# A change to a kernel

A Trainium2 kernel in Tile for eight cores. Each change is traced through the code before it is run; then its result is given, and at the end why.

## The inputs

From the reference program:

~~~python
D_MODEL = 2048
BATCH = 1
SEQ = 256
DEPTH = 1
CHUNK = 64
Q_BLOCK = 128
SB_HEAD_DIM = 128
SB_WIDTH = D_MODEL // 4
SB_HEADS = SB_WIDTH // SB_HEAD_DIM
FOX_HEAD_DIM = 128
FOX_WIDTH = D_MODEL // 4
FOX_HEADS = FOX_WIDTH // FOX_HEAD_DIM
RWKV_HEAD_DIM = 64
RWKV_WIDTH = D_MODEL // 2
RWKV_HEADS = RWKV_WIDTH // RWKV_HEAD_DIM
DECAY_LORA = 64
AAA_LORA = 64
GATE_LORA = 160
RWKV_IN = 3 * RWKV_WIDTH + DECAY_LORA + AAA_LORA + GATE_LORA
N_BRANCHES = 3
N_IN = 3 * SB_WIDTH + 3 * FOX_WIDTH + FOX_HEADS + RWKV_IN + N_BRANCHES * D_MODEL
D_FF = 4 * D_MODEL
RMS_EPS = 1e-6
RWKV_GN_EPS = 64e-5
kernel_name = 'hybrid_sb_fox_rwkv7_block'
_drawn_inputs = setup_float32
def setup_float32(seed: int = 0) -> dict:
    key = jax.random.key(0)
    ks = jax.random.split(key, 24)
    L, D = DEPTH, D_MODEL
    def nrm(k, shape, scale):
        return jax.random.normal(k, shape, jnp.float32) * scale
    return {
        'x': nrm(ks[0], (BATCH, SEQ, D), 1.0),
        'norm_mix_pre': 1.0 + nrm(ks[1], (L, D), 0.05),
        'norm_mix_post': 1.0 + nrm(ks[2], (L, D), 0.05),
        'norm_mlp_pre': 1.0 + nrm(ks[3], (L, D), 0.05),
        'norm_mlp_post': 1.0 + nrm(ks[4], (L, D), 0.05),
        'w_in': nrm(ks[5], (L, D, N_IN), D ** -0.5),
        'b_forget': 1.0 + nrm(ks[6], (L, FOX_HEADS), 0.5),
        'rwkv_mu': jax.random.uniform(ks[7], (L, RWKV_IN), jnp.float32),
        'rwkv_w0': nrm(ks[8], (L, RWKV_WIDTH), 0.5),
        'rwkv_w_up': nrm(ks[9], (L, DECAY_LORA, RWKV_WIDTH), 0.5 * DECAY_LORA ** -0.5),
        'rwkv_a0': nrm(ks[10], (L, RWKV_WIDTH), 0.1),
        'rwkv_a_up': nrm(ks[11], (L, AAA_LORA, RWKV_WIDTH), 0.5 * AAA_LORA ** -0.5),
        'rwkv_g_up': nrm(ks[12], (L, GATE_LORA, RWKV_WIDTH), GATE_LORA ** -0.5),
        'rwkv_k_k': 0.85 + nrm(ks[13], (L, RWKV_WIDTH), 0.05),
        'rwkv_k_a': 1.0 + nrm(ks[14], (L, RWKV_WIDTH), 0.05),
        'rwkv_r_k': nrm(ks[15], (L, RWKV_HEADS, RWKV_HEAD_DIM), 0.1),
        'rwkv_ln_w': 1.0 + nrm(ks[16], (L, RWKV_WIDTH), 0.05),
        'rwkv_ln_b': nrm(ks[17], (L, RWKV_WIDTH), 0.01),
        'w_branch_a': nrm(ks[18], (L, SB_WIDTH, D), SB_WIDTH ** -0.5),
        'w_branch_b': nrm(ks[19], (L, FOX_WIDTH, D), FOX_WIDTH ** -0.5),
        'w_branch_c': nrm(ks[20], (L, RWKV_WIDTH, D), RWKV_WIDTH ** -0.5),
        'w_out': nrm(ks[21], (L, D, D), D ** -0.5),
        'w_mlp_up': nrm(ks[22], (L, D, D_FF), D ** -0.5),
        'w_mlp_down': nrm(ks[23], (L, D_FF, D), D_FF ** -0.5),
    }
def setup_float32(seed=0):
    import zlib
    import numpy as np
    out = dict(_drawn_inputs(seed))
    spreads = {}
    factors = {'rwkv_k_k': 52.361, 'rwkv_ln_w': 2.799, 'rwkv_ln_b': 25.048}
    for name, (base, spread) in spreads.items():
        noise = np.random.default_rng([zlib.crc32(name.encode()), seed]).standard_normal(out[name].shape)
        drawn = base * np.exp(spread * noise) if base else spread * noise
        out[name] = __import__('jax').numpy.asarray(drawn.astype(out[name].dtype))
    for name, factor in factors.items():
        out[name] = (out[name] * factor).astype(out[name].dtype)
    return out
def setup_inputs():
    return {k: jnp.asarray(v).astype(jnp.bfloat16) for k, v in setup_float32(0).items()}
~~~

## The kernel

This version passes the check below. Parts that the changes do not touch are left out, as marked.

~~~python
import numpy as np
import concourse.bass as bass
from concourse import mybir
BF = mybir.dt.bfloat16
F32 = mybir.dt.float32
AF = mybir.ActivationFunctionType
OP = mybir.AluOpType
GROUPS = [list(range(8))]
D = 2048
EXPS = float(np.exp(-0.5))
LN2 = float(np.log(2.0))
def input_shard_spec():
    c = ("core_a", "core_b", "hbm")
    return {
        "rwkv_w0": (None, c), "rwkv_a0": (None, c), "rwkv_k_k": (None, c), "rwkv_k_a": (None, c),
        "rwkv_ln_w": (None, c), "rwkv_ln_b": (None, c), "rwkv_r_k": (None, c, None),
        "rwkv_w_up": (None, None, c), "rwkv_a_up": (None, None, c), "rwkv_g_up": (None, None, c),
        "w_branch_a": (None, None, c), "w_branch_b": (None, None, c), "w_branch_c": (None, None, c),
        "w_out": (None, c, None), "w_mlp_up": (None, None, c), "w_mlp_down": (None, c, None),
    }
def _constants():
    import ml_dtypes
    k = np.arange(128)
    j = np.arange(64)
    bf = {}
# ... lines 26 to 31 left out
    two = lambda m: np.concatenate([m, m], axis=0)
    bf["kmask"] = two(np.concatenate([strict, incl], axis=1))
    bf["nincl"] = two(-incl)
    for lv in range(6):
        b = 1 << lv
        blk = j // b
        m = ((blk[:, None] // 2 == blk[None, :] // 2) & (blk[:, None] == blk[None, :] + 1)).astype(np.float64)
        bf["lt%d" % lv] = two(-m.T)
    bf["sl"] = two(strict.T)
    bf["eye2"] = two(np.eye(64))
    sel8 = np.zeros((128, 128))
    for q in range(8):
# ... lines 44 to 70 left out
def kernel(tc, ins, outs):
    nc = tc.nc
    V, S, G, T = nc.vector, nc.scalar, nc.gpsimd, nc.tensor
# ... lines 74 to 81 left out
    tpid = nc.tensor.partition_id()
    SYNC = mybir.DependencyInfo(mybir.DependencyClass.Sync, mybir.DependencyReason.DATA)
    NOSYNC = mybir.DependencyInfo(mybir.DependencyClass.NoSync, mybir.DependencyReason.DATA)
    def after(inst, prev, info=NOSYNC):
        tc.add_manual_dep(inst.ins, prev.ins.name, info, reason="order")
        return inst
    from contextlib import ExitStack
    with ExitStack() as st:
        wp = st.enter_context(tc.sbuf_pool(name="wp", bufs=1))
        ap_ = st.enter_context(tc.sbuf_pool(name="act", bufs=1))
        wk = st.enter_context(tc.sbuf_pool(name="wk", bufs=2))
        mm = st.enter_context(tc.psum_pool(name="mm", bufs=2))
        ch = st.enter_context(tc.psum_pool(name="ch", bufs=4))
        at = st.enter_context(tc.psum_pool(name="at", bufs=2))
        def t1(shape, dt, name, tag=None):
            return ap_.tile(shape, dt, name=name, tag=tag or name)
        def psum(pool, shape, dt, tag):
            return pool.tile(shape, dt, name=tag, tag=tag)
        def MM(o=F32, w=512):
            return psum(mm, [128, w], o, "mm")
        def CH(o=F32, w=512):
            return psum(ch, [128, w], o, "ch")
        def AT(o=F32, w=512):
            return psum(at, [128, w], o, "at")
        bulks = []
        hold = [None]
        def bulk(dst, src):
            d = nc.sync.dma_start(out=dst, in_=src)
            if len(bulks) >= 5:
                after(d, bulks[-5], SYNC)
            bulks.append(d)
            return d
        def bulks_k(dst, src, n, step):
            for q in range(0, n, step):
                bulk(dst[:, q:q + step], src[:, q:q + step])
        def small(dst, src):
            return nc.sync.dma_start(out=dst, in_=src)
        xt = [t1([128, D], BF, "xt%d" % h) for h in range(2)]
        for h in range(2):
# ... lines 121 to 126 left out
        prow2 = t1([16, 128], BF, "prow2")
        S.dma_start(out=cb[:, 0:128], in_=bft[:, 0:128])
        S.dma_start(out=prow[:], in_=ins["norm_mix_pre"][0].rearrange("(k p) -> k p", p=128))
        PC = {}
        mu = ins["rwkv_mu"]
        G.dma_start(out=prow2[0:3, :], in_=mu[0, 0:3072].rearrange("(i f) -> i f", i=3)[:, bass.ds(gpid * 128, 128)])
        G.dma_start(out=prow2[3:5, :], in_=mu[0, 3072:3328].rearrange("(k p) -> k p", p=128))
        G.dma_start(out=prow2[5:6, 0:32], in_=mu[:, 3328:3360])
        G.dma_start(out=prow2[5:6, 32:128], in_=mu[:, 3072:3168])
        for i, nme in enumerate(["mu_r", "mu_k", "mu_v", "mu_wa", "mu_g0", "mu_g1"]):
            PC[nme] = 16 + i
        r = 6
        for nme in ["rwkv_w0", "rwkv_a0", "rwkv_k_k", "rwkv_k_a"]:
# ... lines 140 to 143 left out
        G.dma_start(out=cb[:, 128:], in_=bft[:, 128:])
        def C(name):
            o, w = off[name]
            return cb[:, o:o + w]
        def CF(name):
            o, w = foff[name]
            return cf[:, o:o + w]
        w_inr = w_in.rearrange("(k p) f -> p k f", p=128)
        wl = wp.tile([128, 2, 292], BF, name="wl")
# ... lines 153 to 155 left out
        wra = [wp.tile([128, 2, 16, 128], BF, name="wra%d" % i, tag="wd%d" % i) for i in range(3)]
        wsl = [wra[i // 2][:, i % 2] for i in range(6)]
        WK, WR, WV, WQA, WKA, WVA = wsl
        def ldw(dst, c0):
            bulks_k(dst, w_inr[:, :, bass.ds(c0, 128)], 16, 4)
        ldw(WK, pid * 128 + 4100)
        wup = wp.tile([128, 128], BF, name="wup")
        gup0 = wp.tile([128, 128], BF, name="gup0")
        gup1 = wp.tile([32, 128], BF, name="gup1")
# ... lines 165 to 167 left out
        small(gup0[:], ins["rwkv_g_up"][0, 0:128])
        small(gup1[:], ins["rwkv_g_up"][0, 128:160])
        ldw(WV, pid * 128 + 5124)
        for nme in ["rwkv_ln_w", "rwkv_ln_b"]:
            small(prow2[r:r + 1, :], ins[nme][:, :])
            PC[nme] = 16 + r
            r += 1
        small(prow2[r:r + 1, :], ins["rwkv_r_k"][:, :, :].rearrange("o a b -> o (a b)"))
        PC["r_k"] = 16 + r
        r += 1
        selc = t1([128, 3], F32, "selc")
        bfb = t1([128, 1], BF, "bfb")
        small(selc[:], selt[bass.ds(pid, 1)].rearrange("o p c -> (o p) c"))
# ... lines 181 to 185 left out
        wg = [wp.tile([128, 16, 256], BF, name="wg%d" % i, tag="wd3" if i == 0 else "wg%d" % i) for i in range(3)]
        for i in range(3):
            bulks_k(wg[i], w_inr[:, :, bass.ds(pid * 256 + 6436 + 2048 * i, 256)], 16, 4)
        wba = wp.tile([128, 4, 256], BF, name="wba")
        wbb = wp.tile([128, 4, 256], BF, name="wbb")
        wbc = wp.tile([128, 8, 256], BF, name="wbc")
# ... lines 192 to 195 left out
        for i, nme in enumerate(["norm_mix_post", "norm_mlp_pre", "norm_mlp_post"]):
            small(grow[:, i], ins[nme][0].rearrange("(q f) -> q f", q=8))
        wo = wp.tile([128, 2, D], BF, name="wo")
# ... lines 199 to 203 left out
        for q in range(8):
            small(xres[q * 16:(q + 1) * 16],
                  x[0].rearrange("(h t) f -> t h f", h=2)[bass.ds(pid * 16, 16), :, q * 256:(q + 1) * 256])
        wu = wp.tile([128, 16, 1024], BF, name="wu")
        bulks_k(wu, ins["w_mlp_up"][0].rearrange("(k p) f -> p k f", p=128), 16, 1)
        wdr = ins["w_mlp_down"][0].rearrange("(k p) f -> p k f", p=128)
        ident = C("ident")
        SET6, SET0 = "natural_log_exp_and_others", "exp_and_others"
        S.preload_act_table_set(SET6)
# ... lines 213 to 218 left out
        onesb = t1([128, 128], F32, "onesb")
        V.memset(onesb[:], 1.0)
        pv = t1([128, 32], F32, "pv")
# ... lines 222 to 226 left out
        uT = t1([128, 16, 256], BF, "uT")
# ... lines 228 to 241 left out
        RB = t1([128, 256], F32, "RB")
        prb = AT()
        for h in range(2):
            dg = wk.tile([128, 128], F32, name="dg", tag="dg")
            G.tensor_tensor(dg[:], ident, rstd[:, h:h + 1].to_broadcast([128, 128]), OP.mult)
            T.matmul(prb[:, h * 128:h * 128 + 128], onesb[:], dg[:], start=True, stop=True)
        S.activation(RB[:], prb[:, 0:256], AF.Copy)
        pp2 = AT(BF, 1024)
        T.transpose(pp2[:, 0:r], prow2[0:r, :], ident[0:r, 0:r])
        V.tensor_copy(pv[:, 16:16 + r], pp2[:, 0:r])
        om = t1([128, 32], F32, "om")
        V.tensor_scalar(om[:, 16:16 + r], pv[:, 16:16 + r], -1.0, 1.0, OP.mult, OP.add)
        def P(name):
            return pv[:, PC[name]:PC[name] + 1]
        def OM(name):
            return om[:, PC[name]:PC[name] + 1]
        hv = t1([128, 4], F32, "hv")
        V.tensor_scalar(hv[:, 0:2], pv[:, PC["rwkv_w0"]:PC["rwkv_w0"] + 2], 0.5, None, OP.mult)
        V.tensor_scalar(hv[:, 2:3], P("rwkv_k_a"), 0.5, None, OP.mult)
        V.tensor_scalar(hv[:, 3:4], P("rwkv_k_a"), -0.5, 1.0, OP.mult, OP.add)
        def exchange(dst, src, **kw):
            with tc.collective(replica_groups=GROUPS, shared_outs=[dst], sems=1) as cc:
                (rs,) = cc.sems
                inc = cc.remote_dma_broadcast_einops(dst, src, remote_sem=rs, **kw)
                cc.wait_inc(rs, inc, acquire=[dst])
        plA, plB = CH(), CH()
        for b, (o, c0, m) in enumerate([(plA[:, 0:256], 0, 128), (plA[:, 256:512], 128, 128), (plB[0:36, 0:256], 256, 36)]):
            for k in range(2):
                T.matmul(o, wl[:, k, c0:c0 + m], uT[:, bass.ds(tpid * 2 + k, 1), :].rearrange("p o t -> p (o t)"),
                         start=k == 0, stop=k == 1)
        V.tensor_tensor(lpart[0:36, 2], plB[0:36, 0:256], RB[0:36], OP.mult)
        V.tensor_tensor(lpart[:, 0:2], plA[:].rearrange("p (b n) -> p b n", b=2),
                        RB[:].unsqueeze(1).to_broadcast([128, 2, 256]), OP.mult)
        lrecv = t1([128, 768], BF, "lrecv", "za")
        exchange(lrecv[:], lpart[:].rearrange("p b t -> p (b t)"), rearrange="R (S i) f -> S (R i) f", sizes=dict(i=16))
        psA, psB_ = CH(), CH()
        T.matmul(psA[0:16, :], C("g16"), lrecv[:, 0:512], start=True, stop=True)
        T.matmul(psB_[0:16, 0:256], C("g16"), lrecv[:, 512:768], start=True, stop=True)
        lsum = t1([16, 768], BF, "lsum")
        V.tensor_copy(lsum[:, 0:512], psA[0:16, :])
        S.activation(lsum[:, 512:768], psB_[0:16, 0:256], AF.Copy)
        lf = t1([128, 3, 256], BF, "lf")
        exchange(lf[:].rearrange("p b t -> p (b t)"), lsum[:], repeat="R i f -> S (R i) f")
        def proj(o, w, c0, m, n0=0, n1=256):
            for k in range(16):
                T.matmul(o, w[:, k, c0:c0 + m], uT[:, k, n0:n1], start=k == 0, stop=k == 15)
        def shifted(w, mu_, outt, nm):
            ps = MM()
            zr = t1([128, 257], BF, "zr" + nm)
            G.memset(zr[:, 0:1], 0.0)
            proj(ps[:, 0:256], w, 0, 128)
            V.tensor_tensor(zr[:, 1:257], ps[:, 0:256], RB[:], OP.mult)
            tmp = wk.tile([128, 256], BF, name="shtmp", tag="shtmp")
            V.tensor_scalar(tmp[:], zr[:, 1:257], OM(mu_), None, OP.mult)
            V.scalar_tensor_tensor(outt[:], zr[:, 0:256], P(mu_), tmp[:], OP.mult, OP.add)
        kx = t1([128, 256], BF, "kx")
        rx = t1([128, 256], BF, "rx")
        vx = t1([128, 256], BF, "vx")
        shifted(WK, "mu_k", kx, "k")
        ksq = t1([128, 256], BF, "ksq")
        S.activation(ksq[:], kx[:], AF.Square, scale=P("rwkv_k_k"))
        pn = CH()
        T.matmul(pn[:, 0:256], C("blk"), ksq[:], start=True, stop=True)
# ... lines 305 to 309 left out
        V.scalar_tensor_tensor(kk[:], kx[:], P("rwkv_k_k"), rn[:], OP.mult, OP.mult)
        kkh = t1([128, 256], BF, "kkh")
        V.tensor_scalar(kkh[:], kk[:], 0.5, None, OP.mult)
        shifted(WR, "mu_r", rx, "r")
        shifted(WV, "mu_v", vx, "v")
        pre0 = after(S.preload_act_table_set(SET0), lastln)
        zs = t1([128, 3, 256], BF, "zs")
        for b, (m, mu_) in enumerate([(128, "mu_wa"), (128, "mu_g0"), (32, "mu_g1")]):
# ... lines 318 to 334 left out
        dd = t1([128, 4, 65], F32, "dd")
# ... lines 336 to 345 left out
        gam = t1([128, 3], F32, "gam")
# ... lines 347 to 350 left out
        exps = []
        def actE(*a, **k):
            i = after(S.activation(*a, **k), pre6)
            exps.append(i)
            return i
# ... lines 356 to 362 left out
        ar = t1([128, 4, 128], BF, "ar")
        V.tensor_tensor(ar[:, :, 0:64], c4(kk[:]), ee[:, :, 0:64], OP.mult)
        bt = t1([128, 4, 64], BF, "bt")
        V.tensor_tensor(bt[:], c4(kka[:]), en[:], OP.mult)
        V.tensor_tensor(ar[:, :, 64:128], c4(rx[:]), ee[:, :, 1:65], OP.mult)
        kt = t1([128, 4, 64], BF, "kt")
        V.tensor_tensor(kt[:], c4(k2[:]), en[:], OP.mult)
        def hs(h):
            return slice(64 * h, 64 * h + 64)
        bc4 = lambda m: m.unsqueeze(1).to_broadcast([128, 4, m.shape[-1]])
        v3 = lambda p: p[:, 0:256].rearrange("p (c n) -> p c n", c=4)
        v4 = lambda p: p[:].rearrange("p (c n) -> p c n", c=4)
        def pairs(o, lhs, rhs, extra=None):
            for c in range(4):
                for h in range(2):
                    if extra is not None:
                        T.matmul(o[hs(h), c], ident[hs(h), hs(h)], extra[hs(h), c], start=True, stop=False)
                    T.matmul(o[hs(h), c], lhs[hs(h), c], rhs[hs(h), c], start=extra is None, stop=True)
        psB3 = v4(CH())
        pairs(psB3, bt, ar)
        psL3 = v3(CH())
        pairs(psL3, ar[:, :, 0:64], bt)
        NE = wk.tile([128, 4, 64], BF, name="NE", tag="NE")
        V.tensor_tensor(NE[:], psB3[:, :, 0:64], bc4(C("lt0")), OP.mult)
        A = wk.tile([128, 4, 64], BF, name="A", tag="A")
        V.tensor_tensor(A[:], psL3, bc4(C("sl")), OP.mult)
        V.tensor_tensor(A[:], A[:], bc4(C("eye2")), OP.add)
        Cm = wk.tile([128, 4, 64], BF, name="Cm", tag="Cm")
        V.tensor_tensor(Cm[:], psB3[:, :, 0:64], bc4(C("kmask")[:, 0:64]), OP.mult)
        V.tensor_tensor(Cm[:], Cm[:], bc4(C("eye2")), OP.add)
        BB = t1([128, 4, 128], BF, "BB")
        V.tensor_tensor(BB[:, :, 64:128], psB3[:, :, 64:128], bc4(C("nincl")), OP.mult)
        psK3 = v4(CH())
        pairs(psK3, kt, ar)
        KM = t1([128, 4, 128], BF, "KM")
        V.tensor_tensor(KM[:], psK3, bc4(C("kmask")), OP.mult)
        ptk = CH(BF, 1024)
        ptk4 = ptk[:].rearrange("p (s c n) -> p s c n", s=4, c=4)
        vx3 = c4(vx[:])
        for si, src in enumerate([vx3, kt, bt, ar]):
            for c in range(4):
                for h in range(2):
                    s_ = src[hs(h), c, 0:64]
                    T.transpose(ptk4[hs(h), si, c], s_, ident[hs(h), hs(h)])
        vk = t1([128, 2, 4, 64], BF, "vk")
        S.activation(vk[:], ptk4[:, 0:2], AF.Copy)
        Y = wk.tile([128, 4, 128], BF, name="Yr", tag="Yr")
        S.activation(Y[:, :, 0:64], ptk4[:, 3], AF.Copy)
        S.activation(BB[:, :, 0:64], ptk4[:, 2], AF.Copy, scale=-1.0)
        vtok, ktok = vk[:, 0], vk[:, 1]
        pX = v3(CH())
        pairs(pX, KM[:, :, 0:64], vtok)
        S.activation(Y[:, :, 64:128], pX, AF.Copy)
        for lv in range(6):
            if lv < 5:
                pC = v3(CH())
                pairs(pC, A, NE, extra=Cm)
            if lv < 4:
                pA = v3(CH())
                pairs(pA, NE, A, extra=A)
            pY_ = v4(CH())
            pairs(pY_, NE, Y, extra=Y)
            if lv < 5:
                NEn = wk.tile([128, 4, 64], BF, name="NE", tag="NE")
                V.tensor_tensor(NEn[:], pC, bc4(C("lt%d" % (lv + 1))), OP.mult)
            if lv < 4:
                An = wk.tile([128, 4, 64], BF, name="A", tag="A")
                V.tensor_copy(An[:], pA)
                Cn = wk.tile([128, 4, 64], BF, name="Cm", tag="Cm")
                S.activation(Cn[:], pC, AF.Copy)
            Yn = wk.tile([128, 4, 128], BF, name="Yr", tag="Yr") if lv < 5 else t1([128, 4, 128], BF, "TAX")
            S.activation(Yn[:], pY_, AF.Copy)
            if lv < 5:
                NE = NEn
            if lv < 4:
                A, Cm = An, Cn
            Y = Yn
        TAX = Y
        pMR3 = v4(CH())
        pairs(pMR3, TAX[:, :, 0:64], BB)
        MT = t1([128, 4, 64], BF, "MT")
        V.tensor_copy(MT[:], pMR3[:, :, 0:64])
        RT = t1([128, 4, 64], BF, "RT")
        V.tensor_tensor(RT[:], pMR3[:, :, 64:128], ar[:, :, 64:128], OP.add)
        ST = [None]
        for c in range(3):
            pS = CH()
            for h in range(2):
                o = pS[hs(h), 0:64]
                T.matmul(o, ktok[hs(h), c], vtok[hs(h), c], start=True, stop=False)
                T.matmul(o, BB[hs(h), c, 0:64], TAX[hs(h), c, 64:128], start=False, stop=c == 0)
                if c > 0:
                    T.matmul(o, ident[hs(h), hs(h)], ST[c][hs(h)], start=False, stop=False)
                    T.matmul(o, MT[hs(h), c], ST[c][hs(h)], start=False, stop=True)
            s_ = t1([128, 64], BF, "ST%d" % (c + 1))
            V.tensor_scalar(s_[:], pS[:, 0:64], gam[:, c:c + 1], None, OP.mult)
            ST.append(s_)
        V.tensor_scalar(zs[:, 1], zs[:, 1], 0.5, 0.5, OP.mult, OP.add)
        V.tensor_scalar(zs[0:32, 2], zs[0:32, 2], 0.5, 0.5, OP.mult, OP.add)
        pg = CH()
# ... lines 463 to 467 left out
        V.scalar_tensor_tensor(rk[:], rx[:], P("r_k"), k2[:], OP.mult, OP.mult)
        pbon = CH()
        T.matmul(pbon[:, 0:256], C("blk"), rk[:], start=True, stop=True)
        bon = t1([128, 256], F32, "bon")
        V.tensor_tensor(bon[:], pbon[:, 0:256], vx[:], OP.mult)
        V.tensor_scalar(bon[:], bon[:], P("rwkv_ln_b"), None, OP.add)
        yl = [t1([128, 128], BF, "yl%d" % h) for h in range(2)]
        ya = t1([128, 256], BF, "ya")
        for hf in range(2):
            pY = CH()
            for ci in range(2):
                c = hf * 2 + ci
# ... lines 480 to 485 left out
            bs = wk.tile([128, 2, 6], F32, name="bs", tag="bs")
            bm = wk.tile([128, 2, 2], F32, name="bm", tag="bm")
            for ci in range(2):
                V.bn_stats(bs[:, ci], pY[:, ci * 64:ci * 64 + 64])
                V.bn_aggr(bm[:, ci], bs[:, ci])
            gr = wk.tile([128, 2], F32, name="gr", tag="gr")
            actE(gr[:], bm[:, :, 1], AF.Ln, bias=epst[:, 1:2])
            actE(gr[:], gr[:], AF.Exp, scale=-0.5)
            yn = wk.tile([128, 2, 64], BF, name="yn", tag="yn")
# ... lines 495 to 501 left out
            yt = wk.tile([128, 128], F32, name="yt", tag="yt")
            sl = slice(hf * 128, hf * 128 + 128)
            V.scalar_tensor_tensor(yt[:], pyt[:, 0:128], P("rwkv_ln_w"), bon[:, sl], OP.mult, OP.add)
            V.tensor_tensor(yl[hf][:], yt[:], gg[:, sl], OP.mult)
        qT = t1([128, 256], BF, "qT")
        kT = t1([128, 256], BF, "kT")
        va = t1([128, 2, 128], BF, "va")
        pq = MM()
# ... lines 510 to 597 left out
        py = AT()
# ... lines 599 to 602 left out
        T.matmul(py[:, 128:256], va[:, 0], pT_[:, 1], start=False, stop=False)
        T.matmul(py[:, 128:256], va[:, 1], pT_[:, 2], start=False, stop=True)
        V.tensor_copy(ya[:], py[:, 0:256])
        gpre = t1([128, 2, 2, 3, 128], BF, "gpre")
        gts = gpre
        for b in range(3):
            for m in range(2):
                pg_ = MM()
                proj(pg_[:, 0:256], wg[b], m * 128, 128)
                V.tensor_tensor(gpre[:, :, m, b], pg_[:, 0:256].rearrange("p (h t) -> p h t", h=2),
                                RB[:].rearrange("p (h t) -> p h t", h=2), OP.mult)
        prg = S.preload_act_table_set(SET0)
        for e_ in exps:
            after(prg, e_)
        for h in range(2):
            lastg = after(S.activation(gts[:, h], gpre[:, h], AF.Tanh, scale=0.5), prg)
        prn = after(S.preload_act_table_set(SET6), lastg)
        gn = t1([128, 3, 256], F32, "gn")
        for i in range(3):
            pgn = AT()
# ... lines 623 to 629 left out
        mT = [t1([128, 2, 128], BF, "mT%d" % h) for h in range(2)]
        recv = [t1([128, 8, 256], BF, "recv%d" % h) for h in range(2)]
        def rows_out(h, lhs, nk, w, dst, name, sc):
            part = t1([128, D], BF, name, "part%d" % h)
            last = []
            for cb_ in range(4):
                po = MM()
                for k in range(nk):
                    i = T.matmul(po[:], lhs(k), w(k)[:, cb_ * 512:cb_ * 512 + 512], start=k == 0, stop=k == nk - 1)
                last.append(i)
                if cb_ % 2 == 0:
                    V.tensor_scalar(part[:, cb_ * 512:cb_ * 512 + 512], po[:], sc, None, OP.mult)
                else:
                    S.activation(part[:, cb_ * 512:cb_ * 512 + 512], po[:], AF.Copy, scale=sc)
            exchange(dst[:], part[:], rearrange="R (S i) (q f) -> S (q i) R f", sizes=dict(q=8, i=16))
            return last
        def reduce(rcv, order):
            pr = AT()
            for rr in range(8):
                i = T.matmul(pr[:, 0:256], ident, rcv[:, rr], start=rr == 0, stop=rr == 7)
                if rr == 0 and order is not None:
                    after(i, order)
            return pr
        def rms(src, scr):
            ss = wk.tile([128, 1], F32, name="ss", tag="ss")
            S.activation(scr[:], src, AF.Square, accum_out=ss[:])
            pg2 = AT()
            T.matmul(pg2[:, 0:1], CF("gsum"), ss[:], start=True, stop=True)
            rs_ = wk.tile([128, 1], F32, name="rs_", tag="rs_")
            after(S.activation(rs_[:], pg2[:, 0:1], AF.Ln, scale=1.0 / D, bias=epst[:, 0:1]), prn)
            S.activation(rs_[:], rs_[:], AF.Exp, scale=-0.5)
            return rs_
        pab = []
        for m in range(2):
# ... lines 664 to 668 left out
            for k in range(4):
                T.matmul(p2[:, 1], wbb[:, k, cs_], eva[:, 4 + k], start=k == 0, stop=k == 3)
            pab.append(p2)
        gab = [t1([128, 2, 128], F32, "gab%d" % h, ["rn", "sw"][h]) for h in range(2)]
        for h in range(2):
            for m in range(2):
                gm = t1([128, 2, 128], F32, "gm", "RB")
                V.scalar_tensor_tensor(gm[:], gts[:, h, m, 0:2], 1.0, pab[m][:, :, h * 128:h * 128 + 128], OP.add, OP.mult)
                V.tensor_tensor(gab[h][:, m], gm[:, 0], gm[:, 1], OP.add)
        order = []
        for h in range(2):
            pc = CH()
            pc2 = pc[:, 0:256].rearrange("p (m n) -> p m n", m=2)
            for m in range(2):
                for k in range(8):
                    T.matmul(pc2[:, m], wbc[:, k, m * 128:m * 128 + 128], evc[h][:, k], start=k == 0, stop=k == 7)
            gc = t1([128, 2, 128], F32, "gc", "ones")
            V.scalar_tensor_tensor(gc[:], gts[:, h, :, 2], 1.0, pc2, OP.add, OP.mult)
            V.tensor_tensor(mT[h][:], gc[:], gab[h][:], OP.add)
            order = rows_out(h, lambda k: mT[h][:, k], 2, lambda k: wo[:, k], recv[h], "pto%d" % h, 0.5)
        x2 = [t1([128, 256], F32, "x2%d" % h, ["dd", "cs"][h]) for h in range(2)]
        hT = [t1([128, 8, 2, 8, 16], BF, "hT%d" % h, "xt%d" % h) for h in range(2)]
        for h in range(2):
# ... lines 692 to 697 left out
            hh = wk.tile([128, 256], BF, name="hh", tag="hh")
# ... lines 699 to 702 left out
            hl = t1([128, 256], BF, "hl%d" % h)
            V.tensor_copy(hl[:], pht[:, 0:256])
            exchange(hT[h][:].rearrange("p r c q i -> p r (c q i)"), hl[:], repeat="R p f -> S p R f")
        hid = [t1([128, 8, 128], BF, "hid%d" % h, ["lf", "hid1"][h]) for h in range(2)]
        for h in range(2):
            for fg in range(2):
                pu = MM()
# ... lines 710 to 714 left out
                            T.matmul(pu[:, f * 128:f * 128 + 128], wu[:, k, ff * 128:ff * 128 + 128],
                                     hT[h][:, :, c, q, :], start=k == 0, stop=k == 15)
                rl = wk.tile([128, 512], BF, name="rl", tag="rl")
                S.activation(rl[:], pu[:], AF.Relu)
                V.tensor_tensor(hid[h][:, fg * 4:fg * 4 + 4], rl[:].rearrange("p (f t) -> p f t", f=4),
                                rl[:].rearrange("p (f t) -> p f t", f=4), OP.mult)
        wd = [wp.tile([128, 2, D], BF, name="wdn%d" % i, tag="wd%d" % i) for i in range(4)]
        for i in range(4):
            bulks_k(wd[i], wdr[:, 2 * i:2 * i + 2], 2, 1)
        recv2 = [t1([128, 8, 256], BF, "recv2%d" % h, "recv%d" % h) for h in range(2)]
        for h in range(2):
            order = rows_out(h, lambda k: hid[h][:, k], 8, lambda k: wd[k // 2][:, k % 2], recv2[h], "dpart%d" % h, 1.0)
        for h in range(2):
            pr = reduce(recv2[h], order[1] if h == 0 else order[3])
            scr = t1([128, 256], F32, "scr", "lb")
# ... lines 730 to 738 left out
~~~

## The check

Each version is built for the chip and then run in the instruction-level simulator with its race detector on. The run must end, and the outputs must be finite and agree with the reference within bounds. A version can fail by a data race, a semaphore race, a deadlock, NaN or inf, wrong values, a read of memory that it has not written, or a refusal by the build. The simulator fills memory that was never written with NaN and refuses most reads of bytes that still belong to an earlier tile. Tile gives a tile its slot at its first write; tiles of one tag take their slots in the order in which the code first writes them, while other ready work may be reordered; a deadlock over slots is found when the kernel is built.

## Change 1, to the kernel above

~~~diff
--- before.py
+++ after.py
@@ -36,7 +36,7 @@
         b = 1 << lv
         blk = j // b
         m = ((blk[:, None] // 2 == blk[None, :] // 2) & (blk[:, None] == blk[None, :] + 1)).astype(np.float64)
-        bf["lt%d" % lv] = two(-m.T)
+        bf["lt%d" % lv] = two((np.eye(64) if lv else 0) - m.T)
     bf["sl"] = two(strict.T)
     bf["eye2"] = two(np.eye(64))
     sel8 = np.zeros((128, 128))
@@ -104,16 +104,17 @@
         def AT(o=F32, w=512):
             return psum(at, [128, w], o, "at")
         bulks = []
-        hold = [None]
-        def bulk(dst, src):
+        def bulk(dst, src, depth=5, gate=None):
             d = nc.sync.dma_start(out=dst, in_=src)
-            if len(bulks) >= 5:
-                after(d, bulks[-5], SYNC)
+            if gate is not None:
+                after(d, gate, SYNC)
+            if len(bulks) >= depth:
+                after(d, bulks[-depth], SYNC)
             bulks.append(d)
             return d
-        def bulks_k(dst, src, n, step):
+        def bulks_k(dst, src, n, step, depth=5, gate=None):
             for q in range(0, n, step):
-                bulk(dst[:, q:q + step], src[:, q:q + step])
+                bulk(dst[:, q:q + step], src[:, q:q + step], depth, gate)
         def small(dst, src):
             return nc.sync.dma_start(out=dst, in_=src)
         xt = [t1([128, D], BF, "xt%d" % h) for h in range(2)]
@@ -127,6 +128,11 @@
         prow2 = t1([16, 128], BF, "prow2")
         S.dma_start(out=cb[:, 0:128], in_=bft[:, 0:128])
         S.dma_start(out=prow[:], in_=ins["norm_mix_pre"][0].rearrange("(k p) -> k p", p=128))
+        warm = t1([128, 512], BF, "warm", "hid1")
+        V.memset(warm[:], 0.0)
+        pwm = MM()
+        for i in range(9):
+            T.matmul(pwm[:], warm[:, 0:128], warm[:], start=True, stop=True)
         PC = {}
         mu = ins["rwkv_mu"]
         G.dma_start(out=prow2[0:3, :], in_=mu[0, 0:3072].rearrange("(i f) -> i f", i=3)[:, bass.ds(gpid * 128, 128)])
@@ -168,13 +174,12 @@
         small(gup0[:], ins["rwkv_g_up"][0, 0:128])
         small(gup1[:], ins["rwkv_g_up"][0, 128:160])
         ldw(WV, pid * 128 + 5124)
-        for nme in ["rwkv_ln_w", "rwkv_ln_b"]:
-            small(prow2[r:r + 1, :], ins[nme][:, :])
-            PC[nme] = 16 + r
-            r += 1
-        small(prow2[r:r + 1, :], ins["rwkv_r_k"][:, :, :].rearrange("o a b -> o (a b)"))
-        PC["r_k"] = 16 + r
-        r += 1
+        prow3 = t1([3, 128], BF, "prow3")
+        for i, nme in enumerate(["rwkv_ln_w", "rwkv_ln_b"]):
+            small(prow3[i:i + 1, :], ins[nme][:, :])
+            PC[nme] = 16 + r + i
+        small(prow3[2:3, :], ins["rwkv_r_k"][:, :, :].rearrange("o a b -> o (a b)"))
+        PC["r_k"] = 18 + r
         selc = t1([128, 3], F32, "selc")
         bfb = t1([128, 1], BF, "bfb")
         small(selc[:], selt[bass.ds(pid, 1)].rearrange("o p c -> (o p) c"))
@@ -205,7 +210,7 @@
             small(xres[q * 16:(q + 1) * 16],
                   x[0].rearrange("(h t) f -> t h f", h=2)[bass.ds(pid * 16, 16), :, q * 256:(q + 1) * 256])
         wu = wp.tile([128, 16, 1024], BF, name="wu")
-        bulks_k(wu, ins["w_mlp_up"][0].rearrange("(k p) f -> p k f", p=128), 16, 1)
+        bulks_k(wu, ins["w_mlp_up"][0].rearrange("(k p) f -> p k f", p=128), 16, 1, 3)
         wdr = ins["w_mlp_down"][0].rearrange("(k p) f -> p k f", p=128)
         ident = C("ident")
         SET6, SET0 = "natural_log_exp_and_others", "exp_and_others"
@@ -244,10 +249,10 @@
         for h in range(2):
             dg = wk.tile([128, 128], F32, name="dg", tag="dg")
             G.tensor_tensor(dg[:], ident, rstd[:, h:h + 1].to_broadcast([128, 128]), OP.mult)
-            T.matmul(prb[:, h * 128:h * 128 + 128], onesb[:], dg[:], start=True, stop=True)
+            prbm = T.matmul(prb[:, h * 128:h * 128 + 128], onesb[:], dg[:], start=True, stop=True)
         S.activation(RB[:], prb[:, 0:256], AF.Copy)
         pp2 = AT(BF, 1024)
-        T.transpose(pp2[:, 0:r], prow2[0:r, :], ident[0:r, 0:r])
+        ppt = T.transpose(pp2[:, 0:r], prow2[0:r, :], ident[0:r, 0:r])
         V.tensor_copy(pv[:, 16:16 + r], pp2[:, 0:r])
         om = t1([128, 32], F32, "om")
         V.tensor_scalar(om[:, 16:16 + r], pv[:, 16:16 + r], -1.0, 1.0, OP.mult, OP.add)
@@ -267,37 +272,43 @@
         plA, plB = CH(), CH()
         for b, (o, c0, m) in enumerate([(plA[:, 0:256], 0, 128), (plA[:, 256:512], 128, 128), (plB[0:36, 0:256], 256, 36)]):
             for k in range(2):
-                T.matmul(o, wl[:, k, c0:c0 + m], uT[:, bass.ds(tpid * 2 + k, 1), :].rearrange("p o t -> p (o t)"),
-                         start=k == 0, stop=k == 1)
+                plm = T.matmul(o, wl[:, k, c0:c0 + m], uT[:, bass.ds(tpid * 2 + k, 1), :].rearrange("p o t -> p (o t)"),
+                               start=k == 0, stop=k == 1)
+                if b == 0 and k == 0:
+                    after(plm, prbm)
         V.tensor_tensor(lpart[0:36, 2], plB[0:36, 0:256], RB[0:36], OP.mult)
         V.tensor_tensor(lpart[:, 0:2], plA[:].rearrange("p (b n) -> p b n", b=2),
                         RB[:].unsqueeze(1).to_broadcast([128, 2, 256]), OP.mult)
         lrecv = t1([128, 768], BF, "lrecv", "za")
         exchange(lrecv[:], lpart[:].rearrange("p b t -> p (b t)"), rearrange="R (S i) f -> S (R i) f", sizes=dict(i=16))
         psA, psB_ = CH(), CH()
-        T.matmul(psA[0:16, :], C("g16"), lrecv[:, 0:512], start=True, stop=True)
-        T.matmul(psB_[0:16, 0:256], C("g16"), lrecv[:, 512:768], start=True, stop=True)
+        g16a = T.matmul(psA[0:16, :], C("g16"), lrecv[:, 0:512], start=True, stop=True)
+        g16m = T.matmul(psB_[0:16, 0:256], C("g16"), lrecv[:, 512:768], start=True, stop=True)
         lsum = t1([16, 768], BF, "lsum")
         V.tensor_copy(lsum[:, 0:512], psA[0:16, :])
         S.activation(lsum[:, 512:768], psB_[0:16, 0:256], AF.Copy)
         lf = t1([128, 3, 256], BF, "lf")
         exchange(lf[:].rearrange("p b t -> p (b t)"), lsum[:], repeat="R i f -> S (R i) f")
         def proj(o, w, c0, m, n0=0, n1=256):
+            r_ = []
             for k in range(16):
-                T.matmul(o, w[:, k, c0:c0 + m], uT[:, k, n0:n1], start=k == 0, stop=k == 15)
+                r_.append(T.matmul(o, w[:, k, c0:c0 + m], uT[:, k, n0:n1], start=k == 0, stop=k == 15))
+            return r_
         def shifted(w, mu_, outt, nm):
             ps = MM()
             zr = t1([128, 257], BF, "zr" + nm)
             G.memset(zr[:, 0:1], 0.0)
-            proj(ps[:, 0:256], w, 0, 128)
+            mms = proj(ps[:, 0:256], w, 0, 128)
             V.tensor_tensor(zr[:, 1:257], ps[:, 0:256], RB[:], OP.mult)
             tmp = wk.tile([128, 256], BF, name="shtmp", tag="shtmp")
             V.tensor_scalar(tmp[:], zr[:, 1:257], OM(mu_), None, OP.mult)
             V.scalar_tensor_tensor(outt[:], zr[:, 0:256], P(mu_), tmp[:], OP.mult, OP.add)
+            return mms
         kx = t1([128, 256], BF, "kx")
         rx = t1([128, 256], BF, "rx")
         vx = t1([128, 256], BF, "vx")
-        shifted(WK, "mu_k", kx, "k")
+        mk = shifted(WK, "mu_k", kx, "k")
+        after(mk[8], plm)
         ksq = t1([128, 256], BF, "ksq")
         S.activation(ksq[:], kx[:], AF.Square, scale=P("rwkv_k_k"))
         pn = CH()
@@ -310,8 +321,15 @@
         V.scalar_tensor_tensor(kk[:], kx[:], P("rwkv_k_k"), rn[:], OP.mult, OP.mult)
         kkh = t1([128, 256], BF, "kkh")
         V.tensor_scalar(kkh[:], kk[:], 0.5, None, OP.mult)
-        shifted(WR, "mu_r", rx, "r")
-        shifted(WV, "mu_v", vx, "v")
+        mr = shifted(WR, "mu_r", rx, "r")
+        after(mr[0], mk[15])
+        after(g16a, mr[7])
+        after(mr[8], g16m)
+        mv_ = shifted(WV, "mu_v", vx, "v")
+        after(mv_[0], mr[15])
+        pp3 = AT(BF, 1024)
+        T.transpose(pp3[:, 0:3], prow3[:], ident[0:3, 0:3])
+        V.tensor_copy(pv[:, 16 + r:19 + r], pp3[:, 0:3])
         pre0 = after(S.preload_act_table_set(SET0), lastln)
         zs = t1([128, 3, 256], BF, "zs")
         for b, (m, mu_) in enumerate([(128, "mu_wa"), (128, "mu_g0"), (32, "mu_g1")]):
@@ -382,61 +400,75 @@
         pairs(psB3, bt, ar)
         psL3 = v3(CH())
         pairs(psL3, ar[:, :, 0:64], bt)
+        psK3 = v4(CH())
+        pairs(psK3, kt, ar)
         NE = wk.tile([128, 4, 64], BF, name="NE", tag="NE")
         V.tensor_tensor(NE[:], psB3[:, :, 0:64], bc4(C("lt0")), OP.mult)
         A = wk.tile([128, 4, 64], BF, name="A", tag="A")
         V.tensor_tensor(A[:], psL3, bc4(C("sl")), OP.mult)
-        V.tensor_tensor(A[:], A[:], bc4(C("eye2")), OP.add)
+        G.tensor_tensor(A[:], A[:], bc4(C("eye2")), OP.add)
         Cm = wk.tile([128, 4, 64], BF, name="Cm", tag="Cm")
         V.tensor_tensor(Cm[:], psB3[:, :, 0:64], bc4(C("kmask")[:, 0:64]), OP.mult)
         V.tensor_tensor(Cm[:], Cm[:], bc4(C("eye2")), OP.add)
+        KM = t1([128, 4, 128], BF, "KM")
+        V.tensor_tensor(KM[:, :, 0:64], psK3[:, :, 0:64], bc4(C("kmask")[:, 0:64]), OP.mult)
         BB = t1([128, 4, 128], BF, "BB")
-        V.tensor_tensor(BB[:, :, 64:128], psB3[:, :, 64:128], bc4(C("nincl")), OP.mult)
-        psK3 = v4(CH())
-        pairs(psK3, kt, ar)
-        KM = t1([128, 4, 128], BF, "KM")
-        V.tensor_tensor(KM[:], psK3, bc4(C("kmask")), OP.mult)
+        bbt = t1([128, 4, 64], BF, "bbt")
+        S.activation(bbt[:], psB3[:, :, 64:128], AF.Copy)
+        kmt = t1([128, 4, 64], BF, "kmt")
+        S.activation(kmt[:], psK3[:, :, 64:128], AF.Copy)
+        G.tensor_tensor(BB[:, :, 64:128], bbt[:], bc4(C("nincl")), OP.mult)
+        G.tensor_tensor(KM[:, :, 64:128], kmt[:], bc4(C("kmask")[:, 64:128]), OP.mult)
+        def elim(lv, NE, A, Cm):
+            ex = lv == 0
+            NEn = An = Cn = None
+            if lv < 5:
+                pC = v3(CH())
+                pairs(pC, A, NE, extra=Cm if ex else None)
+                NEn = wk.tile([128, 4, 64], BF, name="NE%d" % lv, tag="NE")
+                V.tensor_tensor(NEn[:], pC, bc4(C("lt%d" % (lv + 1))), OP.mult)
+            if lv < 4:
+                pA = v3(CH())
+                pairs(pA, NE, A, extra=A if ex else None)
+                An = wk.tile([128, 4, 64], BF, name="A", tag="A")
+                V.tensor_copy(An[:], pA)
+                Cn = wk.tile([128, 4, 64], BF, name="Cm", tag="Cm")
+                if lv % 2:
+                    V.tensor_copy(Cn[:], pC)
+                else:
+                    S.activation(Cn[:], pC, AF.Copy)
+            return NEn, An, Cn
+        def elimY(lv, NE, Y):
+            pY_ = v4(CH())
+            pairs(pY_, NE, Y, extra=Y if lv == 0 else None)
+            Yn = wk.tile([128, 4, 128], BF, name="Yr", tag="Yr") if lv < 5 else t1([128, 4, 128], BF, "TAX")
+            S.activation(Yn[:], pY_, AF.Copy)
+            return Yn
+        NE1, A, Cm = elim(0, NE, A, Cm)
         ptk = CH(BF, 1024)
         ptk4 = ptk[:].rearrange("p (s c n) -> p s c n", s=4, c=4)
         vx3 = c4(vx[:])
-        for si, src in enumerate([vx3, kt, bt, ar]):
+        for si, src in enumerate([vx3, ar, kt, bt]):
             for c in range(4):
                 for h in range(2):
                     s_ = src[hs(h), c, 0:64]
                     T.transpose(ptk4[hs(h), si, c], s_, ident[hs(h), hs(h)])
         vk = t1([128, 2, 4, 64], BF, "vk")
-        S.activation(vk[:], ptk4[:, 0:2], AF.Copy)
+        vtok, ktok = vk[:, 0], vk[:, 1]
         Y = wk.tile([128, 4, 128], BF, name="Yr", tag="Yr")
-        S.activation(Y[:, :, 0:64], ptk4[:, 3], AF.Copy)
-        S.activation(BB[:, :, 0:64], ptk4[:, 2], AF.Copy, scale=-1.0)
-        vtok, ktok = vk[:, 0], vk[:, 1]
+        S.activation(vk[:, 0], ptk4[:, 0], AF.Copy)
+        S.activation(Y[:, :, 0:64], ptk4[:, 1], AF.Copy)
         pX = v3(CH())
         pairs(pX, KM[:, :, 0:64], vtok)
         S.activation(Y[:, :, 64:128], pX, AF.Copy)
-        for lv in range(6):
-            if lv < 5:
-                pC = v3(CH())
-                pairs(pC, A, NE, extra=Cm)
-            if lv < 4:
-                pA = v3(CH())
-                pairs(pA, NE, A, extra=A)
-            pY_ = v4(CH())
-            pairs(pY_, NE, Y, extra=Y)
-            if lv < 5:
-                NEn = wk.tile([128, 4, 64], BF, name="NE", tag="NE")
-                V.tensor_tensor(NEn[:], pC, bc4(C("lt%d" % (lv + 1))), OP.mult)
-            if lv < 4:
-                An = wk.tile([128, 4, 64], BF, name="A", tag="A")
-                V.tensor_copy(An[:], pA)
-                Cn = wk.tile([128, 4, 64], BF, name="Cm", tag="Cm")
-                S.activation(Cn[:], pC, AF.Copy)
-            Yn = wk.tile([128, 4, 128], BF, name="Yr", tag="Yr") if lv < 5 else t1([128, 4, 128], BF, "TAX")
-            S.activation(Yn[:], pY_, AF.Copy)
-            if lv < 5:
-                NE = NEn
-            if lv < 4:
-                A, Cm = An, Cn
-            Y = Yn
+        Y = elimY(0, NE, Y)
+        NE = NE1
+        S.activation(BB[:, :, 0:64], ptk4[:, 3], AF.Copy, scale=-1.0)
+        S.activation(vk[:, 1], ptk4[:, 2], AF.Copy)
+        for lv in range(1, 6):
+            NEn, A, Cm = elim(lv, NE, A, Cm)
+            Y = elimY(lv, NE, Y)
+            NE = NEn
         TAX = Y
         pMR3 = v4(CH())
         pairs(pMR3, TAX[:, :, 0:64], BB)
@@ -444,19 +476,6 @@
         V.tensor_copy(MT[:], pMR3[:, :, 0:64])
         RT = t1([128, 4, 64], BF, "RT")
         V.tensor_tensor(RT[:], pMR3[:, :, 64:128], ar[:, :, 64:128], OP.add)
-        ST = [None]
-        for c in range(3):
-            pS = CH()
-            for h in range(2):
-                o = pS[hs(h), 0:64]
-                T.matmul(o, ktok[hs(h), c], vtok[hs(h), c], start=True, stop=False)
-                T.matmul(o, BB[hs(h), c, 0:64], TAX[hs(h), c, 64:128], start=False, stop=c == 0)
-                if c > 0:
-                    T.matmul(o, ident[hs(h), hs(h)], ST[c][hs(h)], start=False, stop=False)
-                    T.matmul(o, MT[hs(h), c], ST[c][hs(h)], start=False, stop=True)
-            s_ = t1([128, 64], BF, "ST%d" % (c + 1))
-            V.tensor_scalar(s_[:], pS[:, 0:64], gam[:, c:c + 1], None, OP.mult)
-            ST.append(s_)
         V.tensor_scalar(zs[:, 1], zs[:, 1], 0.5, 0.5, OP.mult, OP.add)
         V.tensor_scalar(zs[0:32, 2], zs[0:32, 2], 0.5, 0.5, OP.mult, OP.add)
         pg = CH()
@@ -471,9 +490,23 @@
         bon = t1([128, 256], F32, "bon")
         V.tensor_tensor(bon[:], pbon[:, 0:256], vx[:], OP.mult)
         V.tensor_scalar(bon[:], bon[:], P("rwkv_ln_b"), None, OP.add)
+        ST = [None]
+        def state(c):
+            pS = CH()
+            for h in range(2):
+                o = pS[hs(h), 0:64]
+                T.matmul(o, ktok[hs(h), c], vtok[hs(h), c], start=True, stop=False)
+                if c > 0:
+                    T.matmul(o, ident[hs(h), hs(h)], ST[c][hs(h)], start=False, stop=False)
+                T.matmul(o, BB[hs(h), c, 0:64], TAX[hs(h), c, 64:128], start=False, stop=c == 0)
+                if c > 0:
+                    T.matmul(o, MT[hs(h), c], ST[c][hs(h)], start=False, stop=True)
+            s_ = t1([128, 64], BF, "ST%d" % (c + 1))
+            V.tensor_scalar(s_[:], pS[:, 0:64], gam[:, c:c + 1], None, OP.mult)
+            ST.append(s_)
         yl = [t1([128, 128], BF, "yl%d" % h) for h in range(2)]
         ya = t1([128, 256], BF, "ya")
-        for hf in range(2):
+        def yout(hf):
             pY = CH()
             for ci in range(2):
                 c = hf * 2 + ci
@@ -487,6 +520,7 @@
             bm = wk.tile([128, 2, 2], F32, name="bm", tag="bm")
             for ci in range(2):
                 V.bn_stats(bs[:, ci], pY[:, ci * 64:ci * 64 + 64])
+            for ci in range(2):
                 V.bn_aggr(bm[:, ci], bs[:, ci])
             gr = wk.tile([128, 2], F32, name="gr", tag="gr")
             actE(gr[:], bm[:, :, 1], AF.Ln, bias=epst[:, 1:2])
@@ -503,6 +537,11 @@
             sl = slice(hf * 128, hf * 128 + 128)
             V.scalar_tensor_tensor(yt[:], pyt[:, 0:128], P("rwkv_ln_w"), bon[:, sl], OP.mult, OP.add)
             V.tensor_tensor(yl[hf][:], yt[:], gg[:, sl], OP.mult)
+        state(0)
+        yout(0)
+        state(1)
+        state(2)
+        yout(1)
         qT = t1([128, 256], BF, "qT")
         kT = t1([128, 256], BF, "kT")
         va = t1([128, 2, 128], BF, "va")
@@ -603,20 +642,21 @@
         T.matmul(py[:, 128:256], va[:, 0], pT_[:, 1], start=False, stop=False)
         T.matmul(py[:, 128:256], va[:, 1], pT_[:, 2], start=False, stop=True)
         V.tensor_copy(ya[:], py[:, 0:256])
-        gpre = t1([128, 2, 2, 3, 128], BF, "gpre")
-        gts = gpre
-        for b in range(3):
+        gts = t1([128, 2, 2, 3, 128], BF, "gpre")
+        lastg = []
+        def gates(h):
+            sl = slice(h * 128, h * 128 + 128)
             for m in range(2):
                 pg_ = MM()
-                proj(pg_[:, 0:256], wg[b], m * 128, 128)
-                V.tensor_tensor(gpre[:, :, m, b], pg_[:, 0:256].rearrange("p (h t) -> p h t", h=2),
-                                RB[:].rearrange("p (h t) -> p h t", h=2), OP.mult)
+                g3 = pg_[:, 0:384].rearrange("p (b n) -> p b n", b=3)
+                for b in range(3):
+                    proj(g3[:, b], wg[b], m * 128, 128, h * 128, h * 128 + 128)
+                V.tensor_tensor(gts[:, h, m], g3, RB[:, sl].unsqueeze(1).to_broadcast([128, 3, 128]), OP.mult)
+            lastg.append(after(S.activation(gts[:, h], gts[:, h], AF.Tanh, scale=0.5), prg))
         prg = S.preload_act_table_set(SET0)
         for e_ in exps:
             after(prg, e_)
-        for h in range(2):
-            lastg = after(S.activation(gts[:, h], gpre[:, h], AF.Tanh, scale=0.5), prg)
-        prn = after(S.preload_act_table_set(SET6), lastg)
+        gates(0)
         gn = t1([128, 3, 256], F32, "gn")
         for i in range(3):
             pgn = AT()
@@ -635,7 +675,7 @@
             for cb_ in range(4):
                 po = MM()
                 for k in range(nk):
-                    i = T.matmul(po[:], lhs(k), w(k)[:, cb_ * 512:cb_ * 512 + 512], start=k == 0, stop=k == nk - 1)
+                    i = T.matmul(po[:], lhs(k), w(k, cb_), start=k == 0, stop=k == nk - 1)
                 last.append(i)
                 if cb_ % 2 == 0:
                     V.tensor_scalar(part[:, cb_ * 512:cb_ * 512 + 512], po[:], sc, None, OP.mult)
@@ -669,14 +709,17 @@
             for k in range(4):
                 T.matmul(p2[:, 1], wbb[:, k, cs_], eva[:, 4 + k], start=k == 0, stop=k == 3)
             pab.append(p2)
+        prn = S.preload_act_table_set(SET6)
         gab = [t1([128, 2, 128], F32, "gab%d" % h, ["rn", "sw"][h]) for h in range(2)]
-        for h in range(2):
+        order = []
+        for h in range(2):
+            if h == 1:
+                gates(1)
+                after(prn, lastg[1])
             for m in range(2):
-                gm = t1([128, 2, 128], F32, "gm", "RB")
+                gm = t1([128, 2, 128], F32, "gm", "dd")
                 V.scalar_tensor_tensor(gm[:], gts[:, h, m, 0:2], 1.0, pab[m][:, :, h * 128:h * 128 + 128], OP.add, OP.mult)
                 V.tensor_tensor(gab[h][:, m], gm[:, 0], gm[:, 1], OP.add)
-        order = []
-        for h in range(2):
             pc = CH()
             pc2 = pc[:, 0:256].rearrange("p (m n) -> p m n", m=2)
             for m in range(2):
@@ -685,7 +728,7 @@
             gc = t1([128, 2, 128], F32, "gc", "ones")
             V.scalar_tensor_tensor(gc[:], gts[:, h, :, 2], 1.0, pc2, OP.add, OP.mult)
             V.tensor_tensor(mT[h][:], gc[:], gab[h][:], OP.add)
-            order = rows_out(h, lambda k: mT[h][:, k], 2, lambda k: wo[:, k], recv[h], "pto%d" % h, 0.5)
+            order = rows_out(h, lambda k: mT[h][:, k], 2, lambda k, c: wo[:, k, c * 512:c * 512 + 512], recv[h], "pto%d" % h, 0.5)
         x2 = [t1([128, 256], F32, "x2%d" % h, ["dd", "cs"][h]) for h in range(2)]
         hT = [t1([128, 8, 2, 8, 16], BF, "hT%d" % h, "xt%d" % h) for h in range(2)]
         for h in range(2):
@@ -703,6 +746,7 @@
             hl = t1([128, 256], BF, "hl%d" % h)
             V.tensor_copy(hl[:], pht[:, 0:256])
             exchange(hT[h][:].rearrange("p r c q i -> p r (c q i)"), hl[:], repeat="R p f -> S p R f")
+        relus = []
         hid = [t1([128, 8, 128], BF, "hid%d" % h, ["lf", "hid1"][h]) for h in range(2)]
         for h in range(2):
             for fg in range(2):
@@ -715,15 +759,15 @@
                             T.matmul(pu[:, f * 128:f * 128 + 128], wu[:, k, ff * 128:ff * 128 + 128],
                                      hT[h][:, :, c, q, :], start=k == 0, stop=k == 15)
                 rl = wk.tile([128, 512], BF, name="rl", tag="rl")
-                S.activation(rl[:], pu[:], AF.Relu)
+                relus.append(S.activation(rl[:], pu[:], AF.Relu))
                 V.tensor_tensor(hid[h][:, fg * 4:fg * 4 + 4], rl[:].rearrange("p (f t) -> p f t", f=4),
                                 rl[:].rearrange("p (f t) -> p f t", f=4), OP.mult)
-        wd = [wp.tile([128, 2, D], BF, name="wdn%d" % i, tag="wd%d" % i) for i in range(4)]
+        wd = [wp.tile([128, 8, 512], BF, name="wdn%d" % i, tag="wd%d" % i) for i in range(4)]
         for i in range(4):
-            bulks_k(wd[i], wdr[:, 2 * i:2 * i + 2], 2, 1)
+            bulks_k(wd[i], wdr[:, :, i * 512:i * 512 + 512], 8, 2, 4, relus[0])
         recv2 = [t1([128, 8, 256], BF, "recv2%d" % h, "recv%d" % h) for h in range(2)]
         for h in range(2):
-            order = rows_out(h, lambda k: hid[h][:, k], 8, lambda k: wd[k // 2][:, k % 2], recv2[h], "dpart%d" % h, 1.0)
+            order = rows_out(h, lambda k: hid[h][:, k], 8, lambda k, c: wd[c][:, k], recv2[h], "dpart%d" % h, 1.0)
         for h in range(2):
             pr = reduce(recv2[h], order[1] if h == 0 else order[3])
             scr = t1([128, 256], F32, "scr", "lb")
~~~

### Trace

1. The hunks, in order.
 - `_constants`: `lt1`..`lt5` gain an identity; `lt0` keeps its value.
 - `bulk`/`bulks_k`: gain `depth` and `gate`; `hold` goes.
 - `warm` (tag `hid1`) and `pwm` (tag `mm`): nine dummy matmuls.
 - `prow3` [3,128] takes three rows from `prow2`.
 - `wu` loads with depth 3.
 - `prbm`, `plm`, `g16a`, `g16m`, `mk`, `mr`, `mv_`: PE order edges. `pp3` (tag `at`) fills `pv`.
 - Elimination: `psK3` earlier, `bbt`, `kmt`, `elim`, `elimY`, new order in `ptk4`.
 - `state(c)` and `yout(hf)` replace two loops; `bn_aggr` is split off.
 - `gates(h)` replaces the gate loop; `prn` moves; `gm` changes tag from `RB` to `dd`.
 - `rows_out` passes `w(k, cb_)`; `wd` becomes [128,8,512] with gate `relus[0]`.

2. Does the identity in the masks keep the elimination's values? Before: `pC = A.T@NE + Cm`, `pA = NE.T@A + A`, `pY = NE.T@Y + Y`. After level 0, `NE` holds I+N, so the identity-free calls give `A.T + A.T@N`, `A + N.T@A` and `Y + N.T@Y`. The last two agree term by term. The first needs `Cm = A.T`. At the start, `psL3` is `ar.T@bt` and `psB3` is `bt.T@ar`, mutual transposes; the masks are `strict.T` and `strict`, and both add `eye2`. At each level `(A + N.T@A).T = A.T + A.T@N`, so the relation persists. Closed in algebra.

3. Is the diagonal that the new mask passes exactly 1? `NEn = pC * lt(lv+1)` keeps `pC`'s diagonal. `m` has its block row one above its column, so `-m.T` is strictly upper. The definition of `strict` is left out; the earlier version's use of one `Cm` with these masks needs the same triangle. Then `A.T` is unit upper, N strictly upper, and no product term reaches the diagonal. Masked entries are finite times 0. The diagonal stays 1.0, exact in bf16.

4. Level bookkeeping. `elim(0)` uses `lt0` without identity, with `extra=Cm` and `extra=A`, and makes `NE1` through `lt1`. `elimY(0, NE)` uses the old `NE` and `extra=Y`; then `NE = NE1`. Middle, lv=3: `elim` makes N through `lt4` and a last `A`. lv=4: `lv < 5` reads that `A`, and `An` returns None. lv=5: nothing is read in `elim`; `elimY(5)` reads level 4's `NE` and writes `TAX`. No None reaches a matmul.

5. Slots there. `NE` has two: at `elim(1)` the third tile needs `NE0`, whose last reader is `elimY(0)`, traced earlier. `A`, `Cm` and `Yr` likewise wait only for earlier-traced readers. In `ch` (4) the order is psB, psL, psK, pC, pA, ptk, pX, pY, pC1, pA1. `pA` needs a free slot, at the latest psB's after its `NE`, `Cm` and `bbt` reads; `pA1` needs one, at the latest `ptk`'s after the `vk[:, 1]` copy. All precede it. The chain goes one way.

6. New operands. `G.tensor_tensor(A...)`, `BB` and `KM` read `bbt`, `kmt`, `A` and constants, all SBUF; the Trainium skill's PSUM page bars GpSimd from PSUM, and ScalarE does the PSUM reads for `bbt` and `kmt`. `KM`'s halves have one writer each. `ptk4` indices: 0 is vx, 1 is ar to `Y`, 2 is kt to `vk[:,1]`, 3 is bt to `BB` with scale -1. They match the new source list. `BB[:,:,0:64]` is written before `pMR3` and `state`.

7. `prow3`. The printed loop starts at r=6 with four names, so r=10 if the left-out body counts one each. Then `PC` is 26, 27 and 28, inside `pv`'s 32 columns, and `pv[:, 16 + r:19 + r]` fills 26:29. First reads of `r_k`, `ln_b` and `ln_w` come later. An odd count of 3: by the PSUM page a 2-byte transpose zeroes the half-word after the last element, here column 3 of a fresh `pp3`, never read. `om` lacks those columns, and `OM` is printed only for mu names.

8. Do the edges to later-traced instructions form a cycle? `after(g16a, mr[7])`, `after(mr[8], g16m)`. `mr[7]` needs `WR`, `uT`, `mk[15]` and an `mm` slot. `mk[8]` needs `plm`, which needs `wl`, `uT` and `prbm`. None needs `lrecv`. `pn` is fifth in the run plA, plB, psA, psB_, pn and may wait behind `psA`; `mr` needs nothing from `pn`. `mr`'s `mm` slot comes from a tile two places earlier, not from `mk`'s. While `mr`'s group is open, `g16a` and `g16m` write other banks, so their `start` clears none of its bits. No cycle.

9. Warm-up. `warm` is wholly written by `V.memset`; `pwm` is never read. `hid1` is next written by the MLP, long after. The slot is given back when the ninth matmul ends.

10. `state` and `yout`. `state(0)` appends `ST[1]`, `yout(0)` covers c=0,1; states 1 and 2 append `ST[2]` and `ST[3]` before `yout(1)`. In `pS`, the first write of each half carries `start=True`; the halves are separate quadrants, so one start does not clear the other's bits.

11. `gates`. `g3` takes 384 fp32, 1536 bytes of a 2 KiB bank. Three groups run one after another; a later `start` clears bits only, and finished columns keep data. Layout [h, m, b, n] fits `gts[:, h, m, 0:2]` and `gts[:, h, :, 2]`. `RB` must now live until `gates(1)`. Would `gm` overwrite it? The diff moves `gm` to `dd`: 1024 bytes in a 1040-byte tag, between the decay tile and `x2[0]`, in written order. That question closes.

12. Table sets. `prn` is traced before `gates(1)` but `after(prn, lastg[1])` puts it behind the second Tanh; `lastg[1]` needs `prg`, `wg` and `RB`, nothing of `prn`. `rms` keeps Ln behind `prn`. The `Copy` in `rows_out(0)` is in every set, per the ScalarE page.

13. Can `pab` hold slots into a deadlock? It now lives across `rows_out(0)` and `gates(1)`, which both take `mm`. The pool of `p2` is in left-out lines. If `ch`: two `pab` and two `pc` fit four slots. If `at`: nothing printed in that stretch takes `at`. Only `mm` would close a loop. This stays an uncertainty, not a finding.

14. `wd`. 8×512 bf16 is 8 KiB, like `wra` and `wg[0]`. Transfers take k pairs 0, 2, 4, 6; `wd[c][:, k]` is [128,512], the right column block. The gate `relus[0]` rests on `hT` and `wu`, traced before; `wd3` waits for `wg[0]`'s last read in `gates(1)`, also before. SP order therefore carries no loop. The depth-3 and depth-4 waits name earlier loads in `bulks`.

15. Space. `bbt` and `kmt` add 512 bytes each per partition and `prow3` 256; the total cannot be formed from the printed lines.

16. Weighing. The riskiest new access is the reuse of `NE` with the identity inside; `A.T = Cm` with a unit diagonal closes it. Next is the longer life of `RB`, closed by `"dd"`. The edges to later-traced instructions form no loop. What remains open is `p2`'s pool and leaked names in unseen lines. The forecast is that this version passes, with a deadlock over `mm` slots the leading alternative.

Verdict before the run: it passes the check (chance of passing: 83 in 100).

### Result

The version passed the check.

## Why change 1 passed

A near version deadlocked:

~~~text
concourse.bass_interp.DeadlockException: Deadlock detected!
Tile gm_1225 (needed by I-1226, InstTensorScalarPtr from kernel.py::721) is waiting for a slot of tag 'RB' of pool 'act' (bufs=1); all of that tag's slots are held by RB_319.
If the tiles on a line above must be live at the same time, raise bufs= for their tag or give some of them another tag.
Core 0, ins I-1222, InstLoadActFuncSet from kernel.py::712 deadlocked waiting for instruction I-1372, InstActivation from kernel.py::655 to start in instruction I-1222
Core 0, ins I-1227, InstTensorTensor from kernel.py::722 deadlocked waiting for instruction I-1226, InstTensorScalarPtr from kernel.py::721 to complete in instruction I-1227
[cut]
~~~

From that version to this one:

~~~diff
--- before.py
+++ after.py
@@ -718,5 +718,5 @@
                 after(prn, lastg[1])
             for m in range(2):
-                gm = t1([128, 2, 128], F32, "gm", "RB")
+                gm = t1([128, 2, 128], F32, "gm", "dd")
                 V.scalar_tensor_tensor(gm[:], gts[:, h, m, 0:2], 1.0, pab[m][:, :, h * 128:h * 128 + 128], OP.add, OP.mult)
                 V.tensor_tensor(gab[h][:, m], gm[:, 0], gm[:, 1], OP.add)
~~~

The near version broke at the longer life of `RB`. In the kernel before the change, `gm` could take tag `"RB"`, because the whole gate loop, which reads `RB[:]`, stood before the first `gm`. Now `gates(1)` runs under `if h == 1:`, so it reads `RB[:, sl]` after the first pass over h.

With `"RB"`, the near version closes a loop. `gm` at h=0 needs the only slot, held by `RB_319` until `gates(1)` has read it. `gates(1)` writes `pg_ = MM()`, and tiles of one tag are first written in code order, so it stands behind the `po = MM()` tiles of `rows_out` at h=0. Those need `mT[0]`, hence `gab[0]`, hence `gm`.

The message prints the first link: `gm_1225` waits for tag `'RB'` with bufs=1. I-1227 waits for I-1226, the write of `gm`. I-1222, likely the moved `prn`, waits for I-1372, likely the second Tanh. The middle links, through `mm`, are read from the code, not the message.

Tag `"dd"` breaks the loop, since `gm` no longer waits for `RB`'s slot. It also fits there: `gm` is 1024 bytes against 1040 for the `dd` tile, and `x2[0]` comes after all four `gm` tiles. The later reads of `dd` lie in left-out lines; the pass covers them.

On a chip. No chip run of this version is shown, and a pass in the simulator leaves that open.

The trace in hindsight. The forecast was right. Step 11 decided it: it saw that `RB` must live until `gates(1)` and closed this with `"dd"`. Its question was "Would `gm` overwrite it?"; the near run shows a slot wait without end, not an overwrite, and the loop through `mm` was not traced.

Step 5 is false in "the third tile needs `NE0`, whose last reader is `elimY(0)`". `name="NE%d" % lv` names the second tile `NE0`; the third needs the first tile, `NE`, whose last reader is `elimY(0)`.

Steps 3, 7 and 13 rested on left-out lines: `strict`, the count to r=10, and the pool of `p2`. The result settles the doubt of step 13 about a deadlock, and that the space of step 15 suffices.

To carry over. When a reader of a bufs=1 tile is moved later, find every tile sharing its tag that is written before that reader, and test whether the reader, also through other tags' slot order, depends on that write.
